# Two-layer decoder with gated linear attention, masked attention, routed experts and recurrence

A Trainium2 kernel in Tile, and a series of changes to it. Each change is traced through the code, then its result is given.

The kernel streams weight chunks into SBUF, splits each into a rounded high part and a residual, and forms products on the Tensor engine as sums over those parts. PSUM is drawn from four tags, `psA` to `psD`, with two one-bank slots each. In the first mixer, projections wait as closures in the list `todo`, and `fill(n, m)` runs n of them, each followed by m entries of the list `side`, which holds the top-k selection steps. A closure's reads and writes enter the program where `fill` calls it, so the fill counts decide whether a result is written before its reader. Semaphores then follow from the recorded reads and writes, with PSUM tracked by bank.

## The inputs

The reference program's inputs, by name, type and shape:

~~~text
x: float32 [1, 256, 1024]
g_mix: float32 [1, 1024]
w_in: float32 [1, 1024, 5432]
w_alpha2: float32 [1, 16, 256]
b_alpha: float32 [1, 256]
g_gla: float32 [1, 128]
w_br_gla: float32 [1, 512, 1024]
g_q: float32 [1, 64]
g_k: float32 [1, 64]
rel_bias: float32 [32, 8]
w_br_att: float32 [1, 512, 1024]
w_out: float32 [1, 1024, 1024]
g_ffn: float32 [1, 1024]
w_rg: float32 [1, 1024, 4]
b_rg: float32 [1, 4]
w_re: float32 [1, 1024, 32]
b_re: float32 [1, 32]
w_gate: float32 [1, 32, 1024, 128]
w_up: float32 [1, 32, 1024, 128]
w_down: float32 [1, 32, 128, 1024]
ffn1_pre_g_2: float32 [2, 1024]
ffn1_w_gate_2: float32 [2, 1024, 2816]
ffn1_w_up_2: float32 [2, 1024, 2816]
ffn1_w_down_2: float32 [2, 2816, 1024]
ffn1_post_g_2: float32 [2, 1024]
mix_pre_g_2: float32 [2, 1024]
mix_post_g_2: float32 [2, 1024]
ffn2_pre_g_2: float32 [2, 1024]
ffn2_w_gate_2: float32 [2, 1024, 2816]
ffn2_w_up_2: float32 [2, 1024, 2816]
ffn2_w_down_2: float32 [2, 2816, 1024]
ffn2_post_g_2: float32 [2, 1024]
rg_w_in_2: float32 [1, 1024, 2688]
rg_conv_w_2: float32 [1, 4, 1344]
rg_conv_b_2: float32 [1, 1344]
rg_w_a_2: float32 [1, 16, 84, 84]
rg_b_a_2: float32 [1, 1344]
rg_w_x_2: float32 [1, 16, 84, 84]
rg_b_x_2: float32 [1, 1344]
rg_lambda_2: float32 [1, 1344]
rg_w_out_2: float32 [1, 1344, 1024]
kv_norm_g_2: float32 [1024]
w_kv_2: float32 [1024, 2048]
w_fgate_2: float32 [1024, 16]
b_fgate_2: float32 [16]
attn_w_q_2: float32 [1, 1024, 1024]
attn_w_o_2: float32 [1, 1024, 1024]
~~~

## The kernel

This version passes the check below. Parts that the changes do not touch are left out, as marked.

~~~python
import math
from contextlib import ExitStack
import numpy as np
import concourse.bass as bass
import concourse.tile as tile
from concourse import mybir
F32 = mybir.dt.float32
FR = mybir.dt.float32r
I32 = mybir.dt.int32
ALU = mybir.AluOpType
AF = mybir.ActivationFunctionType
AX = mybir.AxisListType
PSUM = bass.MemoryType.PSUM
D = 1024
T = 256
FF = 2816
NJ = FF // 256
RNN = 1344
RT = 11
RP = RT * 128
BLK = 84
FA = (2, 2)
TAIL = {('ffn1', 0): 4, ('ffn2', 0): 4, ('ffn1', 1): 3, ('ffn2', 1): 4}
EPS = 1e-6
NEG = -1.0e30
FILL = -3.0e38
MARK = -3.3e38
PAIRS = [(m, k) for m in range(RT) for k in range(RT)
         if any(b * BLK < min(RNN, m * 128 + 128) and (b + 1) * BLK > m * 128
                and b * BLK < min(RNN, k * 128 + 128) and (b + 1) * BLK > k * 128
                for b in range(RNN // BLK))]
SP = np.cumsum([0, 256, 256, 512, 512, 16, 512, 512, 512, 256, 32, 8, 1024, 1024])
(QA, KA, VA, RA, ALR, QB, KB, VB, QI, KI, WI, GA, GB) = [int(v) for v in SP[:-1]]
def _cols(w, c0, n=256):
    return w.reshape(8, 128, -1)[:, :, c0:c0 + n].transpose(1, 0, 2).reshape(128, -1)
def _rows(w, r0, nk):
    return w[r0:r0 + 128 * nk].reshape(nk, 128, -1).transpose(1, 0, 2).reshape(128, -1)
def _rows4(w, c0):
    return w.reshape(4, 128, 1024)[:, :, c0:c0 + 512].transpose(1, 0, 2).reshape(128, -1)
def _bucket():
    rel = np.arange(-255, 257)
    n = np.abs(rel)
    nf = np.maximum(n, 1).astype(np.float32)
    large = 8 + (np.log(nf / np.float32(8)) / np.float32(math.log(16)) * np.float32(8)).astype(np.int32)
    large = np.minimum(large, 15)
    return np.where(rel > 0, 16, 0) + np.where(n < 8, n, large)
def constants():
# ... lines 48 to 61 left out
    ]
    cst = np.ascontiguousarray(np.concatenate([np.asarray(a, np.float32) for a in parts], 1))
    oh = np.ascontiguousarray((np.arange(32)[:, None] == _bucket()[None, :]).astype(np.float32))
    return cst, oh, np.eye(128, dtype=np.float32)
C_ID, C_LT, C_TS, C_TI, C_CI, C_CA, C_AD, C_IO, C_ON, C_W4, C_W8, C_GO = (
    0, 128, 256, 384, 512, 514, 642, 770, 1282, 1410, 1414, 1422)
BG = ['g_mix', 'g_ffn', 'kv_norm_g_2'] + [f'{n}{l}' for l in range(2) for n in (
    'ffn1_pre_g_2', 'ffn1_post_g_2', 'mix_pre_g_2', 'mix_post_g_2', 'ffn2_pre_g_2', 'ffn2_post_g_2')]
def pack(i):
    i = {k: np.asarray(v) for k, v in i.items()}
    w = i['w_in'][0]
    z = lambda *s: np.zeros(s, np.float32)
    ch = []
    for j in range(2):
# ... lines 76 to 79 left out
    ch.append(_cols(misc, 0))
    for c0, n in ((KA, 1), (VA, 2), (QA, 1), (RA, 2), (QB, 2), (KB, 2)):
        for j in range(n):
            ch.append(_cols(w, c0 + 256 * j))
    for nm, c0 in (('w_br_gla', GA), ('w_br_att', GB)):
        for j in range(4):
            ch.append(_cols(w, c0 + 256 * j))
        for j in range(2):
            ch.append(_rows4(i[nm][0], 512 * j))
# ... lines 89 to 95 left out
    def ffn(n, l):
        g, u, d = (i[f'{n}_w_{s}_2'][l] for s in ('gate', 'up', 'down'))
        for j in range(NJ):
            ch.append(_cols(g, 256 * j))
            ch.append(_cols(u, 256 * j))
            if 2 <= j < NJ + 2 - TAIL[n, l]:
                ch.append(_rows(d, 256 * (j - 2), 2))
        for j in range(NJ - TAIL[n, l], NJ):
            ch.append(_rows(d, 256 * j, 2))
# ... lines 105 to 113 left out
    for m, k in PAIRS:
        for s, ww in enumerate((wa, wx)):
            t = z(128, 128)
            for b in range(RNN // BLK):
                lo, hi = b * BLK, (b + 1) * BLK
                k0, k1 = max(lo, k * 128), min(hi, k * 128 + 128)
                m0, m1 = max(lo, m * 128), min(hi, m * 128 + 128)
                if k0 < k1 and m0 < m1:
                    t[k0 - k * 128:k1 - k * 128, m0 - m * 128:m1 - m * 128] = ww[b, k0 - lo:k1 - lo, m0 - lo:m1 - lo]
# ... lines 123 to 139 left out
    ffn('ffn2', 1)
    cst, oh, idn = constants()
    def rt(v):
        v = v.reshape(-1, RNN)
        v = np.concatenate([v, z(v.shape[0], RP - RNN)], 1)
        return v.reshape(-1, RT, 128).transpose(2, 0, 1).reshape(128, -1)
# ... lines 146 to 149 left out
    out = {
# ... lines 151 to 153 left out
        'gc': np.stack([i['g_gla'][0], np.tile(i['g_q'][0], 2), np.tile(i['g_k'][0], 2)], 1),
# ... lines 155 to 161 left out
def build(tc, A, out, dbg=None, stop=None, lookback=(5, 8, 8)):
    nc = tc.nc
    dbg = dbg or (lambda name, ap: None)
    with ExitStack() as ctx:
        _build(tc, nc, A, out, dbg, stop, lookback, ctx)
def _build(tc, nc, A, out, dbg, stop, wbufs, ctx):
    E = ctx.enter_context
    V, S, G, PE = nc.vector, nc.scalar, nc.gpsimd, nc.tensor
    cp = E(tc.tile_pool(name="cp", bufs=1))
    mm = E(tc.tile_pool(name="mm", bufs=2, space=PSUM))
    wr = E(tc.tile_pool(name="wr", bufs=wbufs[0]))
    wh = E(tc.tile_pool(name="wh", bufs=wbufs[1]))
    wl = E(tc.tile_pool(name="wl", bufs=wbufs[2]))
    sm = E(tc.tile_pool(name="sm", bufs=4))
    tp = E(tc.tile_pool(name="tp", bufs=3))
    gp = E(tc.tile_pool(name="gp", bufs=2))
    xp = E(tc.tile_pool(name="xp", bufs=1))
    dr = E(tc.tile_pool(name="dr", bufs=1, space=bass.MemoryType.DRAM))
    def pm(tag="A"):
        return mm.tile([128, 512], F32, name="ps" + tag)
    def wide(tag):
        return [pm(tag), pm(tag)]
    def half(tag="half"):
        return tp.tile([128, 512], F32, name=tag, bufs={"half": 3, "hA": 4, "hC": 4}[tag])
    def accs2():
        return [[pm("C"), pm("C")], [pm("D"), pm("D")]]
    def bcast_rows(ap, n):
        return bass.AP(tensor=ap.tensor, offset=ap.offset, ap=[[0, 128], [1, n]])
    ci = [0]
    class Chunk:
        def __init__(self, nk, eng="AVAV", pool=None):
# ... lines 193 to 196 left out
            for q in range(2):
                hi = (pool or wh).tile([128, 1024], FR, name="hi")
                lo = (pool or wl).tile([128, 1024], FR, name="lo")
                rq = wr.tile([128, 1024], F32, name="raw")
# ... lines 201 to 206 left out
                self.t.append(tuple(z.rearrange("p (k n) -> p k n", k=self.per) for z in (hi, lo)))
        def at(self, k, c0, n):
            return tuple(z[:, k % self.per, c0:c0 + n] for z in self.t[k // self.per])
    class Plain:
        def __init__(self, hi, lo):
            self.t = (hi, lo)
        def at(self, k, c0, n):
            return tuple(z[:, k, c0:c0 + n] for z in self.t)
    def split(hi, lo, src):
        S.copy(hi, src)
        V.tensor_tensor(lo, src, hi.bitcast(F32), op=ALU.subtract)
    def mm3(o, a, b, first, last):
        PE.matmul(o, a[0], b[0], start=first, stop=False)
        PE.matmul(o, a[0], b[1], start=False, stop=False)
        PE.matmul(o, a[1], b[0], start=False, stop=last)
    def mmf(o, a, b, first=True, last=True):
        PE.matmul(o, a, b, start=first, stop=last)
    def turn(o, a, eye):
        if eye is idt:
            PE.transpose(o, a, idt)
        else:
            mmf(o, a, eye)
    def ix(w, *s):
        return tuple(q[s] for q in w)
    h = cp.tile([128, 2, D], F32, name="h")
    xr = A['x'].rearrange("(a p) d -> p a d", p=128)
    idt = cp.tile([128, 128], F32, name="idt")
    nc.sync.dma_start(h[:, 0], xr[:, 0])
    cst = cp.tile([128, A['cst'].shape[1]], F32, name="cst")
    mhalf = cp.tile([128, 8], F32, name="mhalf")
    V.memset(mhalf, -0.5)
    S.activation(sm.tile([128, 8], F32, name="m8"), mhalf, AF.Square)
    flip = cst[:, C_ID:C_ID + 128]
    ones = cst[:, C_ON:C_ON + 128]
    def gain(name):
        t = gp.tile([128, D], F32, name="g")
        nc.sync.dma_start(t, bcast_rows(A['bg'][BG.index(name):BG.index(name) + 1], D))
        return t
    def rsq(y, v, n):
        G.tensor_tensor(y, v, mhalf[:, 0:n], op=ALU.pow)
    def rstd(parts, mul=1.0, meanwhile=lambda j: None):
        ss = sm.tile([128, 2], F32, name="ss")
        v = sm.tile([128, 1], F32, name="v")
        y = sm.tile([128, 1], F32, name="y")
        for j, p_ in enumerate(parts):
            junk = tp.tile([128, 512], F32, name="junk", bufs=1)
            S.activation(junk, p_, AF.Square, accum_out=ss[:, j:j + 1])
            if j == 0:
                V.tensor_scalar(v, ss[:, 0:1], mul / D, mul * EPS, op0=ALU.mult, op1=ALU.add)
            else:
                V.scalar_tensor_tensor(v, ss[:, 1:2], mul / D, v, op0=ALU.mult, op1=ALU.add)
                rsq(y, v, 1)
            meanwhile(j)
        return y
    def transpose_split(src, dst, tt, k0, ptag="B"):
        p = pm(ptag)
        p4 = p.rearrange("p (k t) -> p k t", k=4)
        for k in range(4):
            PE.transpose(p4[:, k], src[:, k * 128:k * 128 + 128], idt)
        s = (slice(None), slice(k0, k0 + 4), slice(tt * 128, tt * 128 + 128))
        split(dst[0][s], dst[1][s], p4)
    def hnorm(tt):
        return rstd([h[:, tt, 0:512], h[:, tt, 512:1024]])
    def pre_a(tt, gb, r=None):
        parts = []
        for hf in range(2):
            s = slice(hf * 512, hf * 512 + 512)
            o = half()
            V.tensor_tensor(o, h[:, tt, s], gb[:, s], op=ALU.mult)
            parts.append(o)
        r = r or hnorm(tt)
        V.tensor_scalar(parts[0], parts[0], r, None, op0=ALU.mult)
        S.activation(parts[1], parts[1], AF.Copy, scale=r)
        return parts, r
    def pre_b(tt, parts, dst, ptag="B"):
        for hf in range(2):
            transpose_split(parts[hf], dst, tt, hf * 4, ptag)
    def pre(tt, gb, dst):
        pre_b(tt, pre_a(tt, gb)[0], dst)
    def newx(n="x"):
        return xp.tile([128, 8, T], FR, name=n + "h"), xp.tile([128, 8, T], FR, name=n + "l")
    def ws(o, W, c0, x, nk=8):
        for k in range(nk):
            mm3(o, W.at(k, c0, 128), ix(x, slice(None), k), k == 0, k == nk - 1)
    def ts(o, x, tt, W, c0, n, nk=8):
        for k0 in range(0, nk, 4):
            for a, b in ((0, 0), (0, 1), (1, 0)):
                for k in range(k0, k0 + 4):
                    mmf(o, x[a][:, k, tt * 128:tt * 128 + 128], W.at(k, c0, n)[b], a + b + k == 0,
                        a == 1 and k == nk - 1)
    def kchunk(eng="AVAV"):
        return Chunk(8, eng)
    def attend_a(qT_, kT_, g4, qt, bias, op, add=None):
        nk = 128 * (qt + 1)
        ps = [pm("A").rearrange("p (a k) -> p a k", a=2) for _ in range(2)]
        for a in range(2):
            for pq in range(2):
                r0 = 64 * pq
                mmf(ps[pq][:, a, 0:nk], qT_[r0:r0 + 64, g4 * 2 + a, qt * 128:qt * 128 + 128],
                    kT_[r0:r0 + 64, g4 * 2 + a, 0:nk])
        out = []
        for pq in range(2):
            lg = half(("hA", "hC")[pq]).rearrange("p (a k) -> p a k", a=2)[:, :, 0:nk]
            mx = sm.tile([128, 2], F32, name="mx2")
            sr = sm.tile([128, 2], F32, name="sr2")
            for a in range(2):
                V.tensor_tensor_reduce(out=lg[:, a], in0=ps[pq][:, a, 0:nk], in1=bias(pq, a), scale=1.0, scalar=FILL,
                                       op0=op, op1=ALU.max, accum_out=mx[:, a:a + 1])
            if add is None:
                V.tensor_scalar(mx, mx, -1.0, None, op0=ALU.mult)
            else:
                V.tensor_tensor(mx, mx, add(pq), op=ALU.add)
                V.scalar_tensor_tensor(mx, mx, -1.0, add(pq), op0=ALU.mult, op1=ALU.add)
            for a in range(2):
                S.activation(lg[:, a], lg[:, a], AF.Exp, bias=mx[:, a:a + 1], accum_out=sr[:, a:a + 1])
            V.reciprocal(sr, sr)
            for a in range(2):
# ... lines 324 to 326 left out
    def attend_b(lgs, v, g4, qt, out_split, eye, tag="C"):
        nk = 128 * (qt + 1)
        po_ = pm(tag)
        PT = []
        for pq in range(2):
            p = pm("B")
            for kt in range(qt + 1):
                for j in range(2):
                    turn(p[:, (kt * 2 + j) * 128:(kt * 2 + j) * 128 + 128], lgs[pq][:, j, kt * 128:kt * 128 + 128], eye)
            t = half(("hA", "hC")[pq])
            S.copy(t[:, 0:2 * nk], p[:, 0:2 * nk])
            PT.append(t)
        for a in range(2):
            for kt in range(qt + 1):
                for pq in range(2):
                    hh = g4 * 4 + 2 * a + pq
                    r0 = 64 * pq
                    mmf(po_[r0:r0 + 64, a * 128:a * 128 + 128], v[:, kt, hh * 64:hh * 64 + 64],
                        PT[pq][:, (kt * 2 + a) * 128:(kt * 2 + a) * 128 + 128], kt == 0, kt == qt)
        s = (slice(None), slice(g4 * 2, g4 * 2 + 2), slice(qt * 128, qt * 128 + 128))
        split(out_split[0][s], out_split[1][s], po_[:, 0:256].rearrange("p (a q) -> p a q", a=2))
    par = cp.tile([128, A['par'].shape[1]], F32, name="par")
    bs = cp.tile([128, 52], F32, name="bs")
    wrt = cp.tile([128, 8, 36], F32, name="wrt")
    wfh = cp.tile([128, 8, 16], FR, name="wfh")
    wfl = cp.tile([128, 8, 16], FR, name="wfl")
    gb = gain('g_mix')
    nc.sync.dma_start(idt, A['idn'])
    X = newx()
    pre(0, gb, X)
    def late_params():
        nc.scalar.dma_start(wrt.rearrange("p k n -> p (k n)"), A['wr'])
        nc.scalar.dma_start(par, A['par'])
        t = half()[:, 0:128]
        nc.scalar.dma_start(t, A['wf'])
        split(wfh, wfl, t.rearrange("p (k n) -> p k n", k=8))
    with ExitStack() as fctx:
        FE = fctx.enter_context
        fb = FE(tc.tile_pool(name="fb", bufs=1))
        ft = FE(tc.tile_pool(name="ft", bufs=2))
        sb_ = FE(tc.tile_pool(name="sb", bufs=1))
        prod = sb_.tile([128, 8, T], F32, name="prod")
        vb = gp.tile([128, D], F32, name="g").rearrange("p (a n) -> p a n", a=2)
        lctx = ExitStack()
        lb = lctx.enter_context(tc.tile_pool(name="lb", bufs=1))
        todo, side = [], []
        def fill(n=1, m=0):
            for _ in range(n):
                if todo:
                    todo.pop(0)()
                for _ in range(m):
                    if side:
                        side.pop(0)()
        def add_ts(nj, tag, done):
            W, ps = [], []
            for tt in range(2):
                for j in range(nj):
                    def f(tt=tt, j=j):
                        if tt == 0:
                            W.append(kchunk("AVAP"))
                        if j == 0 and (nj == 2 or tt == 0):
                            ps.append(pm(tag))
                        c0 = (j if nj == 2 else tt) * 256
                        ts(ps[-1][:, c0:c0 + 256], X, tt, W[j], 0, 256)
                        if j == nj - 1:
                            done(tt, ps[-1])
                    todo.append(f)
        def add_ws(tag, done):
            st = []
            for m in range(2):
                def f(m=m):
                    if m == 0:
                        st.extend((kchunk(), pm(tag)))
                    ws(st[1][:, m * T:m * T + T], st[0], m * 128, X)
                    if m == 1:
                        done(st[1])
                todo.append(f)
        add_ts(2, "D", lambda tt, p: S.copy(vb[:, tt], p))
        gc = fb.tile([128, 3], F32, name="gc")
        rel = fb.tile([32, 8], F32, name="rel")
        ohb = half("hA")[0:32]
        wal = lb.tile([32, 256], F32, name="wal")
        fill()
        nc.sync.dma_start(h[:, 1], xr[:, 1])
        fill()
        for t, u in ((cst, A['cst']), (bs, bcast_rows(A['bs'], 52)), (gc, A['gc']), (rel, A['rel']), (ohb, A['oh']),
                     (wal, A['wal'])):
            nc.sync.dma_start(t, u)
        late = [todo.pop(0), todo.pop(0)]
        pre(1, gb, X)
        qi = fb.tile([128, 2, T], F32, name="qi")
        add_ws("A", lambda p: S.copy(qi.rearrange("p m t -> p (m t)"), p))
        fill(2)
        kiT = fb.tile([128, T], F32, name="kiT")
        aw = fb.tile([64, T], F32, name="aw")
        V.memset(aw[0:32], 1.0)
        def misc(p):
            S.copy(kiT, p[:, 0:T])
            S.copy(aw[0:16], p[0:16, T:2 * T])
            S.activation(aw[32:64], p[32:64, T:2 * T], AF.Copy, scale=1.0 / 16.0)
        add_ws("A", misc)
        fill(2)
        V.tensor_scalar(gc[:, 1:2], gc[:, 1:2], 0.125, None, op0=ALU.mult)
        todo.extend(late)
        ka = lb.tile([128, 512], F32, name="ka")
        kaps = []
        add_ts(1, "A", lambda tt, p: kaps.append(p))
        va = gp.tile([128, D], F32, name="g").rearrange("p (a n) -> p a n", a=2)
        add_ts(2, "D", lambda tt, p: S.copy(va[:, tt], p))
        qaT = fb.tile([128, 2, T], F32, name="qaT")
        add_ws("D", lambda p: S.activation(qaT.rearrange("p a t -> p (a t)"), p, AF.Copy, scale=0.125))
        sr = []
        def swish(tt, p):
            th = half("hC")
            S.activation(th, p, AF.Tanh, scale=0.5)
            V.scalar_tensor_tensor(th, th, 1.0, p, op0=ALU.add, op1=ALU.mult)
            sr.append(th)
        add_ts(2, "D", swish)
        nrm = {}
        def normed(nm):
            def f(tt, p):
                sq = half("hA")
                S.activation(sq, p, AF.Square)
                s8 = sm.tile([128, 8], F32, name="s8")
                y8 = sm.tile([128, 8], F32, name="y8")
                V.tensor_reduce(s8, sq.rearrange("p (a d) -> p a d", a=8), axis=AX.X, op=ALU.add)
                V.tensor_scalar(s8, s8, 1.0 / 64, EPS, op0=ALU.mult, op1=ALU.add)
                rsq(y8, s8, 8)
                qf = half("hA")
                V.tensor_tensor(qf.rearrange("p (a d) -> p a d", a=8), p.rearrange("p (a d) -> p a d", a=8),
                                y8.rearrange("p (a o) -> p a o", o=1).to_broadcast([128, 8, 64]), op=ALU.mult)
                nrm[nm, tt] = qf
            return f
        add_ts(2, "A", normed("q"))
        add_ts(2, "A", normed("k"))
        def add_gates(get):
            for j in range(4):
                add_ws("D", lambda p, j=j: S.activation(
                    get()[:, 2 * j:2 * j + 2].rearrange("p a t -> p (a t)"), p, AF.Tanh, scale=0.5))
        def add_branch(src, done):
            WB = []
            for j in range(2):
                for m2 in range(2):
                    def f(j=j, m2=m2):
                        if m2 == 0:
                            WB.append(Chunk(4))
                        p = pm("D")
                        for m in range(2):
                            ws(p[:, m * T:m * T + T], WB[j], (m2 * 2 + m) * 128, src, nk=4)
                        done(slice(j * 4 + m2 * 2, j * 4 + m2 * 2 + 2), p)
                    todo.append(f)
        def flat(t, s):
            return t[:, s].rearrange("p a t -> p (a t)")
        yT = (fb.tile([128, 4, T], FR, name="yh"), fb.tile([128, 4, T], FR, name="yl"))
        add_gates(lambda: prod)
        add_branch(yT, lambda s, p: V.scalar_tensor_tensor(flat(prod, s), flat(prod, s), 1.0, p, op0=ALU.add,
                                                           op1=ALU.mult))
        pz = pm("C")
        for tt in range(2):
            mmf(pz[:, tt * 256:tt * 256 + 256], aw[0:32, tt * 128:tt * 128 + 128], wal)
        e = half("hC")
        ls = half("hC")
        S.activation(e, pz, AF.Abs)
        S.activation(e, e, AF.Exp, scale=-1.0)
        S.activation(e, e, AF.Ln, bias=ones[:, 0:1])
        V.scalar_tensor_tensor(ls, pz, 0.0, e, op0=ALU.min, op1=ALU.subtract)
        fill()
        wiT = []
        for tt in range(2):
            p = pm("B")
            PE.transpose(p[:, 0:32], aw[32:64, tt * 128:tt * 128 + 128], idt[32:64, 32:64])
            w_ = fb.tile([128, 8], F32, name=f"wi{tt}")
            V.tensor_copy(w_, p[:, 0:8])
            wiT.append(w_)
        d1 = dr.tile([8, 512], F32, name="d1")
        p = pm("B")
        mmf(p[0:8], rel, ohb)
        bv = half("hA")[0:8]
        S.copy(bv, p[0:8])
        nc.gpsimd.dma_start(d1, bv)
        mb, mneg = [], []
        for qt in range(2):
            nk = 128 * (qt + 1)
            sc = ft.tile([128, 256], F32, name="q", bufs=4)[:, 0:nk]
            for hp in range(4):
                p = pm("AB"[hp % 2]).rearrange("p (a k) -> p a k", a=2)
                for a in range(2):
                    hh = hp + 4 * a
                    r0 = 32 * hp
                    mmf(p[:, a, 0:nk], qi[r0:r0 + 32, hh // 4, qt * 128:qt * 128 + 128], kiT[r0:r0 + 32, 0:nk])
                rl = half("hA").rearrange("p (a k) -> p a k", a=2)
                S.activation(rl[:, :, 0:nk], p[:, :, 0:nk], AF.Relu)
                for a in range(2):
                    hh = hp + 4 * a
                    if hh == 0:
                        V.tensor_scalar(sc, rl[:, a, 0:nk], wiT[qt][:, 0:1], None, op0=ALU.mult)
                    else:
                        V.scalar_tensor_tensor(sc, rl[:, a, 0:nk], wiT[qt][:, hh:hh + 1], sc, op0=ALU.mult, op1=ALU.add)
                if hp % 2:
                    fill()
            V.tensor_tensor(sc[:, nk - 128:nk], sc[:, nk - 128:nk], cst[:, C_AD:C_AD + 128], op=ALU.add)
            dbg(f'sc{qt}', sc)
            m_ = ft.tile([128, 256], F32, name="q", bufs=4)[:, 0:nk]
            def top(sc=sc):
                m8 = sm.tile([128, 8], F32, name="m8")
                V.max(out=m8, in_=sc)
                V.match_replace(out=sc, in_to_replace=m8, in_values=sc, imm_value=MARK)
            side.extend([top] * 8)
            side.append(lambda sc=sc, m_=m_: V.tensor_scalar(m_, sc, -3.2e38, NEG, op0=ALU.is_gt, op1=ALU.mult))
            mneg.append(m_)
        dec = lb.tile([128, 2, 4], F32, name="dec")
        ps, pd = pm("C"), pm("B")
        for tt in range(2):
            mmf(ps[:, tt * 256:tt * 256 + 256], cst[:, C_LT:C_LT + 128], ls[:, tt * 256:tt * 256 + 256])
            for hp in range(2):
                mmf(pd[:, hp * 4 + tt * 2:hp * 4 + tt * 2 + 2], ls[:, tt * 256 + hp * 128:tt * 256 + hp * 128 + 128],
                    cst[:, C_CI:C_CI + 2])
        e2 = half("hC")
        S.activation(e2, ps, AF.Exp, scale=1.0 / 16)
        S.activation(dec.rearrange("p a c -> p (a c)"), pd[:, 0:8], AF.Exp, scale=1.0 / 16)
        V.tensor_tensor(ka, kaps[0], e2, op=ALU.mult)
        fill(4, 2)
        St = []
        for c2 in range(2):
            p = pm("A")
            for c in range(2 * c2, 2 * c2 + 2):
                r0 = 64 * (c % 2)
                q = p[:, (c % 2) * 256:(c % 2) * 256 + 256]
                for hh in range(4):
                    mmf(q[64 * (hh % 2):64 * (hh % 2) + 64, (hh // 2) * 128:(hh // 2) * 128 + 128],
                        ka[r0:r0 + 64, c2 * 256 + hh * 64:c2 * 256 + hh * 64 + 64],
                        va[r0:r0 + 64, c2, hh * 128:hh * 128 + 128])
                St.append(lb.tile([128, 2, 128], F32, name="St", bufs=4))
                for hp in range(2):
                    if c == 0:
                        V.tensor_copy(St[c][:, hp], q[:, hp * 128:hp * 128 + 128])
                    else:
                        V.scalar_tensor_tensor(St[c][:, hp], St[c - 1][:, hp], dec[:, hp, c:c + 1],
                                               q[:, hp * 128:hp * 128 + 128], op0=ALU.mult, op1=ALU.add)
        fill(6, 2)
        pe = [pm("C"), pm("C")]
        for c in range(4):
            for pq in range(2):
                for a in range(2):
                    mmf(pe[pq][64 * (c % 2):64 * (c % 2) + 64, (c // 2) * 256 + a * 128:(c // 2) * 256 + a * 128 + 128],
                        qaT[64 * pq:64 * pq + 64, a, c * 64:c * 64 + 64], St[c][64 * pq:64 * pq + 64, a])
        of = []
        for pq in range(2):
            s4 = sm.tile([128, 4], F32, name="s4")
            y4 = sm.tile([128, 4], F32, name="y4")
            sq = half("hC")
            S.activation(sq, pe[pq], AF.Square)
            V.tensor_reduce(s4, sq.rearrange("p (a d) -> p a d", a=4), axis=AX.X, op=ALU.add)
# ... lines 580 to 587 left out
            of.append(sq)
        fill(2, 2)
        for tt in range(2):
            p = pm("C")
# ... lines 592 to 595 left out
            s = (slice(None), slice(0, 4), slice(tt * 128, tt * 128 + 128))
            S.activation(yT[0][s], p4, AF.Copy, scale=gc[:, 0:1])
            V.scalar_tensor_tensor(yT[1][s], p4, gc[:, 0:1], yT[0][s].bitcast(F32), op0=ALU.mult, op1=ALU.subtract)
        lctx.close()
        gbt = FE(tc.tile_pool(name="sg", bufs=1)).tile([128, 8, T], F32, name="gbt")
        add_gates(lambda: gbt)
        while side:
            side.pop(0)()
        for qt in range(2):
            nk = 128 * (qt + 1)
            p = pm("B")
            mmf(p[:, 0:nk], flip, mneg[qt])
            m_ = fb.tile([128, nk], F32, name=f"mb{qt}")
            S.copy(m_, p[:, 0:nk])
            mb.append(m_)
        qT, kT = [fb.tile([128, 4, T], F32, name=nm + "T") for nm in "qk"]
        def spin(nm, tt):
            qf = nrm[nm, tt]
            p2 = pm("B")
            for k in range(4):
                turn(p2[:, k * 128:k * 128 + 128], qf[:, k * 128:k * 128 + 128], flip if nm == "q" else idt)
            S.activation((qT if nm == "q" else kT)[:, :, tt * 128:tt * 128 + 128], p2.rearrange("p (k t) -> p k t", k=4),
                         AF.Copy, scale=gc[:, 1:2] if nm == "q" else gc[:, 2:3])
        atT = (fb.tile([128, 4, T], FR, name="ath"), fb.tile([128, 4, T], FR, name="atl"))
        order = ((0, 0), (0, 1), (1, 0), (1, 1))
        lgs = {}
        def biases(qt, g4):
            nk = 128 * (qt + 1)
            bts = []
            for pq in range(2):
                bt = ft.tile([128, 2, 256], F32, name="bt")[:, :, 0:nk]
# ... lines 627 to 632 left out
        def at_a(i):
            bts = biases(*order[i])
            lgs[i] = attend_a(qT, kT, order[i][1], order[i][0], lambda pq, a: bts[pq][:, a], ALU.add)
        def at_b(i):
            attend_b(lgs[i], vb, order[i][1], order[i][0], atT, flip)
        fill(2)
        spin("q", 0)
        fill(2)
        spin("q", 1)
        fill(2)
        spin("k", 0)
        fill(2)
        spin("k", 1)
        for f, i in ((at_a, 0), (at_a, 1), (at_b, 0), (at_a, 2), (at_b, 1), (at_a, 3), (at_b, 2), (at_b, 3)):
            fill(FA[f is at_b])
            f(i)
        dbg('atT', atT[0].bitcast(F32))
        mx = newx()
        def mixed(s, p):
            t, x0, x1 = flat(gbt, s), flat(mx[0], s), flat(mx[1], s)
            V.scalar_tensor_tensor(t, t, 1.0, p, op0=ALU.add, op1=ALU.mult)
            V.tensor_tensor(t, t, flat(prod, s), op=ALU.add)
            S.activation(x0, t, AF.Copy, scale=0.5)
            V.scalar_tensor_tensor(x1, t, 0.5, x0.bitcast(F32), op0=ALU.mult, op1=ALU.subtract)
        add_branch(atT, mixed)
        fill(len(todo))
        dbg('mixed', mx[0].bitcast(F32))
    late_params()
    bh = cp.tile([128, 22], F32, name="bh")
    nsp = cp.tile([128, 2, 11], F32, name="nsp")
    with ExitStack() as mctx:
        ME = mctx.enter_context
        mp = ME(tc.tile_pool(name="mp", bufs=1))
        mt = ME(tc.tile_pool(name="mt", bufs=2))
        gb = gain('g_ffn')
        xs = (mp.tile([128, 2, D], FR, name="xsh"), mp.tile([128, 2, D], FR, name="xsl"))
        oh = mp.tile([128, 2, 4], F32, name="oh")
        wi = mp.tile([128, 2, 8], F32, name="wi")
        po = accs2()
        WO = [Chunk(2) for _ in range(4)]
        def w_out(tt, k0, k1):
            for nh in range(2):
                for k in range(k0, k1):
                    mm3(po[tt][nh], ix(mx, slice(None), k, slice(tt * 128, tt * 128 + 128)),
                        WO[k // 2].at(k % 2, nh * 512, 512), k == 0, k == 7)
                if k1 == 8:
                    s = slice(nh * 512, nh * 512 + 512)
                    V.tensor_tensor(h[:, tt, s], po[tt][nh], h[:, tt, s], op=ALU.add)
        def first_max(v, n, w0, o, mval):
            q = mt.tile([128, 8], F32, name="fq")
            qm = sm.tile([128, 1], F32, name="fm")
            V.tensor_reduce(mval, v, axis=AX.X, op=ALU.max)
            V.scalar_tensor_tensor(q[:, 0:n], v, mval, cst[:, w0:w0 + n], op0=ALU.is_equal, op1=ALU.mult)
            V.tensor_reduce(qm, q[:, 0:n], axis=AX.X, op=ALU.max)
            V.tensor_scalar(o, q[:, 0:n], qm, None, op0=ALU.is_equal)
        def col(nm):
            return sm.tile([128, 1], F32, name=nm)
        def route(tt):
# ... lines 691 to 707 left out
            L = mt.tile([128, 36], F32, name="L")
# ... lines 709 to 717 left out
        def weigh(tt, L, gm):
# ... lines 719 to 721 left out
            ex = mt.tile([128, 4], F32, name="ex")
            S.activation(ex, L[:, 0:4], AF.Exp, bias=ng, accum_out=gs)
            el = mt.tile([128, 8], F32, name="el")
# ... lines 725 to 727 left out
            o1 = mt.tile([128, 8], F32, name="o1")
            o2 = mt.tile([128, 8], F32, name="o2")
# ... lines 730 to 750 left out
        rk = mp.tile([128, 2], F32, name="rk")
        for tt in range(2):
# ... lines 753 to 757 left out
            t4 = mt.tile([128, 4], F32, name="t4")
            V.tensor_tensor(t4, p[:, 0:4], oh[:, tt], op=ALU.mult)
            V.tensor_reduce(rk[:, tt:tt + 1], t4, axis=AX.X, op=ALU.add)
        def choose(g0, first_slot):
            r_ = rk
            if first_slot:
                r_ = mt.tile([128, 2], F32, name="rk2")
                V.tensor_scalar(r_, rk, -float(first_slot), None, op0=ALU.add)
            sel = mt.tile([128, 2, 256], FR, name="sel")
# ... lines 767 to 769 left out
            return sel, [tuple(mt.tile([128, 8, 128], FR, name=n, bufs=3) for n in ("xgh", "xgl")) for _ in range(2)]
# ... lines 771 to 780 left out
        def weights_of(sel, g):
            cb = mt.tile([128, 8], F32, name="cb")
            p = pm("B")
            for tt in range(2):
                mmf(p[:, 0:8], sel[:, tt, g * 128:g * 128 + 128].bitcast(F32), wi[:, tt], tt == 0, tt == 1)
            V.tensor_copy(cb, p[:, 0:8])
            return cb
        def slots_of(sel, g):
            sT = mt.tile([128, 2, 128], FR, name="sT")
            p = pm("B")
            for tt in range(2):
                PE.transpose(p[:, tt * 128:tt * 128 + 128], sel[:, tt, g * 128:g * 128 + 128].bitcast(F32), idt)
            S.copy(sT, p[:, 0:256].rearrange("p (a t) -> p a t", a=2))
            return sT
        def gate(p, cb, e):
            t = mt.tile([128, 128], F32, name="sgm")
            S.activation(t, p[:, 0:128], AF.Silu)
            V.scalar_tensor_tensor(t, t, cb[:, e:e + 1], p[:, 128:256], op0=ALU.mult, op1=ALU.mult)
            return t
        def turned_split(t):
            p = pm("B")
            PE.transpose(p[:, 0:128], t, idt)
            hd = (mt.tile([128, 128], FR, name="hdh"), mt.tile([128, 128], FR, name="hdl"))
            split(hd[0], hd[1], p[:, 0:128])
            return hd
        def halves(ya):
            yg = [tuple(half(n).bitcast(FR) for n in ("hA", "hC")) for _ in range(2)]
            for nh in range(2):
                split(*yg[nh], ya[nh])
            return yg
        def scatter(yg, sT, tt, nh):
            s = slice(nh * 512, nh * 512 + 512)
            p = pm("B")
            for q in range(2):
                mmf(p, sT[:, tt], yg[nh][q], q == 0, q == 1)
            V.tensor_tensor(h[:, tt, s], p, h[:, tt, s], op=ALU.add)
# ... lines 817 to 823 left out
        nmax = mp.tile([128, 1], F32, name="nmax")
        nint = mp.tile([128, 1], I32, name="nint")
# ... lines 826 to 829 left out
        e = mp.tile([128, 11], F32, name="le")
        s_ = mp.tile([128, 11], F32, name="ls")
        s2 = mp.tile([128, 11], F32, name="ls2")
        po = mp.tile([128, 11], F32, name="lpo")
# ... lines 834 to 851 left out
        DW = None
        def finish(ya, e, hd, DW):
            for nh in range(2):
                mm3(ya[nh], hd, DW.at(e % 2, nh * 512, 512), e == 0, e == 7)
        for g in range(4):
# ... lines 857 to 861 left out
            for e in range(8):
                GU = Chunk(8, "AVAP")
                if e % 2 == 0:
                    DW = Chunk(2, "AVAP")
# ... lines 866 to 883 left out
                def put(i, ya=ya, sT=sT, yg=[]):
                    if not yg:
                        yg.extend(halves(ya))
                    scatter(yg, sT, i // 2, i % 2)
# ... lines 888 to 893 left out
        def quarter_chunk(c, q):
            raw = half()
            nc.sync.dma_start(raw, A['ws'][c][:, q * 512:q * 512 + 512])
            w = tuple(half(n).bitcast(FR) for n in ("hA", "hC"))
            split(*w, raw)
            return w
# ... lines 900 to 929 left out
        def gained(hf):
            t.append(half())
            V.tensor_tensor(t[hf], accs[hf], gq[:, hf * 512:hf * 512 + 512], op=ALU.mult)
# ... lines 933 to 937 left out
    def flush():
        while pend:
            pend.pop()()
    def begin(gb, X, one, two, r=(None, None)):
        p0, r0 = pre_a(0, gb, r[0])
        pre_b(0, p0, X)
        flush()
        one()
        p1, r1 = pre_a(1, gb, r[1])
        two()
        pre_b(1, p1, X)
        return r0, r1
    def ts_a(Ws, X, tt, scale=1.0, tag="A"):
        p = pm(tag)
        for q in range(2):
            ts(p[:, q * 256:q * 256 + 256], X, tt, Ws[q], 0, 256)
        t = half("hA")
        S.activation(t, p, AF.Copy, scale=scale)
        return t
    def ts_b(t, tt, dst):
        p = pm("B")
        for k in range(4):
            PE.transpose(p[:, k * 128:k * 128 + 128], t[:, k * 128:k * 128 + 128], idt)
        dst(tt, p)
    def turned(gb, X, put, eng="AVAV", scale=1.0):
        Ws = [[], []]
        t = {}
        def a(c, tt, tag="A"):
            if not Ws[c]:
                Ws[c].extend([kchunk(eng), kchunk(eng)])
            t[c, tt] = ts_a(Ws[c], X, tt, scale, tag)
        def b(c, tt):
            ts_b(t[c, tt], tt, lambda tt, p: put(c, tt, p))
# ... lines 971 to 973 left out
    def down_pair(accs, tt, hid, DW, first, last):
        for f, nh in (((0, 0), (1, 0), (0, 1), (1, 1)) if last else ((0, 0), (0, 1), (1, 0), (1, 1))):
            mm3(accs[tt][nh], ix(hid, slice(None), f, slice(tt * 128, tt * 128 + 128)),
                DW.at(f, nh * 512, 512), first and f == 0, last and f == 1)
    def ffn(n, l, r=(None, None), nd=4):
        with ExitStack() as c2:
            hp = c2.enter_context(tc.tile_pool(name="hp", bufs=2))
            wd = c2.enter_context(tc.tile_pool(name="wd", bufs=nd or 1))
            gb, gq = gain(f'{n}_pre_g_2{l}'), gain(f'{n}_post_g_2{l}')
            X = newx()
# ... lines 984 to 987 left out
            def dn(j, tts=(0, 1)):
                if dw[j] is None:
                    dw[j] = Chunk(2, pool=wd if nd and j < NJ - 2 else None)
                for tt in tts:
                    down_pair(accs, tt, hid[j], dw[j], j == 0, j == NJ - 1)
            def newhid(j):
                hid[j] = (hp.tile([128, 2, T], FR, name="hh", bufs=4), hp.tile([128, 2, T], FR, name="hl", bufs=4))
            def gu_a(j, tt):
# ... lines 996 to 1001 left out
                t = hp.tile([128, 256], F32, name="hs")
# ... lines 1003 to 1005 left out
            def gu_b(j, tt):
                p = pm("B")
                for f in range(2):
                    PE.transpose(p[:, f * 128:f * 128 + 128], hs[j, tt][:, f * 128:f * 128 + 128], idt)
                s = (slice(None), slice(None), slice(tt * 128, tt * 128 + 128))
                split(hid[j][0][s], hid[j][1][s], p[:, 0:256].rearrange("p (f t) -> p f t", f=2))
            def gu_ws(j):
# ... lines 1013 to 1022 left out
                t = hp.tile([128, 512], F32, name="hs")
# ... lines 1024 to 1064 left out
    def lru(l):
        with ExitStack() as c2:
# ... lines 1067 to 1069 left out
            X = newx()
            lt = c2.enter_context(tc.tile_pool(name="lt", bufs=50))
            def tile_(dt=F32):
                return lt.tile([128, T], dt, name="t")
            rec, rs, ge, aa, th, sq = ([None] * RT for _ in range(6))
            cur = [None, -1]
            def intile(i):
                if cur[1] != i // 2:
                    cur[0], cur[1] = kchunk("AVAP" if i < RT else "VVVP"), i // 2
                return cur[0], (i % 2) * 128
            raw = [tile_() for _ in range(8)]
            def put(c, tt, p):
                for f in range(4):
                    (S.copy if f % 2 else V.tensor_copy)(raw[4 * c + f][:, tt * 128:tt * 128 + 128],
                                                         p[:, f * 128:f * 128 + 128])
# ... lines 1085 to 1107 left out
            def gate_in(m):
                j = (m + 1) // 2
                if m % 2 or m == 0:
                    banks[j] = pm("CDCDAB"[j])
                W, c0 = intile(RT + m)
                ws(banks[j][:, (m + 1) % 2 * T:(m + 1) % 2 * T + T], W, c0, X)
# ... lines 1114 to 1138 left out
            def after(a, b):
                tc.add_manual_dep(b.ins, a.ins.name,
                                  mybir.DependencyInfo(mybir.DependencyClass.NoSync, mybir.DependencyReason.DATA),
                                  reason="one activation table at a time")
# ... lines 1143 to 1176 left out
    with ExitStack() as actx:
        kp = actx.enter_context(tc.tile_pool(name="kp", bufs=1))
        K_ = kp.tile([128, 8, T], F32, name="K")
        Vv = kp.tile([128, 2, D], F32, name="Vv")
        bf = kp.tile([16, 1], F32, name="bf")
        nc.scalar.dma_start(bf, bass.AP(tensor=A['bs'].tensor, offset=A['bs'].offset + 36, ap=[[1, 16], [1, 1]]))
        cq = kp.tile([128, 2, 16], F32, name="cq")
        cT = kp.tile([16, T], F32, name="cT")
        d3 = dr.tile([16, T], F32, name="d3")
        xk = ExitStack()
        xkp = xk.enter_context(tc.tile_pool(name="xk", bufs=1))
        gb = gain('kv_norm_g_2')
        X = (xkp.tile([128, 8, T], FR, name="kxh"), xkp.tile([128, 8, T], FR, name="kxl"))
        def vproj(c, tt):
            if not Ws[c]:
                Ws[c].extend([kchunk(), kchunk()])
            p = pm("AB"[c])
            for q in range(2):
                ts(p[:, q * 256:q * 256 + 256], X, tt, Ws[c][q], 0, 256)
            S.copy(Vv[:, tt, c * 512:c * 512 + 512], p)
# ... lines 1197 to 1199 left out
        for r_ in rk_:
            t = kp.tile([128, 1], F32, name=f"rkv{len(rkv)}")
# ... lines 1202 to 1209 left out
        z = kp.tile([16, T], F32, name="fz")
        e = kp.tile([16, T], F32, name="fe")
# ... lines 1212 to 1223 left out
        for j in range(4):
            W = kchunk()
# ... lines 1226 to 1231 left out
        with ExitStack() as c2:
            ap_ = c2.enter_context(tc.tile_pool(name="ap", bufs=1))
            at = c2.enter_context(tc.tile_pool(name="at", bufs=2))
            gb, gq = gain('mix_pre_g_21'), gain('mix_post_g_21')
            X = newx()
            qT = ap_.tile([128, 8, T], F32, name="aq")
            def put(c, tt, p):
                S.copy(qT[:, 4 * c:4 * c + 4, tt * 128:tt * 128 + 128], p.rearrange("p (k t) -> p k t", k=4))
            ta, tb = turned(gb, X, put, scale=0.125)
            tb(1, 0)
            oT = (ap_.tile([128, 8, T], FR, name="oh"), ap_.tile([128, 8, T], FR, name="ol"))
            cm = cst[:, C_CA:C_CA + 128].rearrange("p (o k) -> p o k", o=1).to_broadcast([128, 4, 128])
            accs = accs2()
            WO = [None] * 4
            def heads(hg, qt):
                nk = 128 * (qt + 1)
                ck = at.tile([128, 4, nk], F32, name=f"ck{qt}")
# ... lines 1249 to 1251 left out
                def c_of(pq):
                    return cq[:, qt, hg * 4 + pq:hg * 4 + 4:2]
                lgs = attend_a(qT, K_, hg, qt, lambda pq, a: ck[:, a * 2 + pq], ALU.subtract, c_of)
                return lgs, Vv, hg, qt, oT, idt, "D"
            def w_o(j, tt):
                if WO[j] is None:
                    WO[j] = Chunk(2)
                for f in range(2):
                    k = 2 * j + f
                    for nh in range(2):
                        mm3(accs[tt][nh], ix(oT, slice(None), k, slice(tt * 128, tt * 128 + 128)),
                            WO[j].at(f, nh * 512, 512), k == 0, k == 7)
# ... lines 1264 to 1287 left out
def kernel(**inputs):
# ... lines 1289 to 1292 left out
    A = {k[3:-5]: nc.dram_tensor(k, v.shape, mybir.dt.from_np(v.dtype), kind="ExternalInput").ap()
         for k, v in arrays.items()}
    out = nc.dram_tensor("out_0_dram", (T, D), F32, kind="ExternalOutput").ap()
# ... lines 1296 to 1300 left out
~~~

## The check

Each version is built for the chip and then run in the instruction-level simulator with its race detector on. The run must end, and the outputs must be finite and agree with the reference within bounds. A version can fail by a data race (a PSUM bank conflict among them), a semaphore race, a deadlock, NaN or inf, wrong values, a read of memory that it has not written, or a refusal by the build. The simulator fills memory that was never written with NaN and refuses most reads of bytes that still belong to an earlier tile. Tile gives a tile its slot at its first write; tiles of one tag take their slots in the order in which the code first writes them, while other ready work may be reordered; a deadlock over slots is found when the kernel is built.

## Change 1, to the kernel above

~~~diff
--- before.py
+++ after.py
@@ -20,6 +20,7 @@
 RP = RT * 128
 BLK = 84
 FA = (2, 2)
+FB = (3, 0, 1, 0)
 TAIL = {('ffn1', 0): 4, ('ffn2', 0): 4, ('ffn1', 1): 3, ('ffn2', 1): 4}
 EPS = 1e-6
 NEG = -1.0e30
@@ -377,13 +378,13 @@
                 for _ in range(m):
                     if side:
                         side.pop(0)()
-        def add_ts(nj, tag, done):
+        def add_ts(nj, tag, done, eng="AVAP"):
             W, ps = [], []
             for tt in range(2):
                 for j in range(nj):
                     def f(tt=tt, j=j):
                         if tt == 0:
-                            W.append(kchunk("AVAP"))
+                            W.append(kchunk(eng))
                         if j == 0 and (nj == 2 or tt == 0):
                             ps.append(pm(tag))
                         c0 = (j if nj == 2 else tt) * 256
@@ -401,7 +402,7 @@
                     if m == 1:
                         done(st[1])
                 todo.append(f)
-        add_ts(2, "D", lambda tt, p: S.copy(vb[:, tt], p))
+        add_ts(2, "D", lambda tt, p: S.copy(vb[:, tt], p), "AVAV")
         gc = fb.tile([128, 3], F32, name="gc")
         rel = fb.tile([32, 8], F32, name="rel")
         ohb = half("hA")[0:32]
@@ -504,6 +505,18 @@
         bv = half("hA")[0:8]
         S.copy(bv, p[0:8])
         nc.gpsimd.dma_start(d1, bv)
+        fill(FB[0])
+        dec = lb.tile([128, 2, 4], F32, name="dec")
+        ps, pd = pm("C"), pm("B")
+        for tt in range(2):
+            mmf(ps[:, tt * 256:tt * 256 + 256], cst[:, C_LT:C_LT + 128], ls[:, tt * 256:tt * 256 + 256])
+            for hp in range(2):
+                mmf(pd[:, hp * 4 + tt * 2:hp * 4 + tt * 2 + 2], ls[:, tt * 256 + hp * 128:tt * 256 + hp * 128 + 128],
+                    cst[:, C_CI:C_CI + 2])
+        e2 = half("hC")
+        S.activation(e2, ps, AF.Exp, scale=1.0 / 16)
+        S.activation(dec.rearrange("p a c -> p (a c)"), pd[:, 0:8], AF.Exp, scale=1.0 / 16)
+        V.tensor_tensor(ka, kaps[0], e2, op=ALU.mult)
         mb, mneg = [], []
         for qt in range(2):
             nk = 128 * (qt + 1)
@@ -529,40 +542,30 @@
             m_ = ft.tile([128, 256], F32, name="q", bufs=4)[:, 0:nk]
             def top(sc=sc):
                 m8 = sm.tile([128, 8], F32, name="m8")
-                V.max(out=m8, in_=sc)
+                with tc.issue_after(anchor.ins):
+                    V.max(out=m8, in_=sc)
                 V.match_replace(out=sc, in_to_replace=m8, in_values=sc, imm_value=MARK)
             side.extend([top] * 8)
             side.append(lambda sc=sc, m_=m_: V.tensor_scalar(m_, sc, -3.2e38, NEG, op0=ALU.is_gt, op1=ALU.mult))
             mneg.append(m_)
-        dec = lb.tile([128, 2, 4], F32, name="dec")
-        ps, pd = pm("C"), pm("B")
-        for tt in range(2):
-            mmf(ps[:, tt * 256:tt * 256 + 256], cst[:, C_LT:C_LT + 128], ls[:, tt * 256:tt * 256 + 256])
+        fill(FB[3])
+        St, up = [], [pm("A"), pm("A")]
+        for c in (0, 2, 1, 3):
+            r0 = 64 * (c % 2)
+            for hh in range(4):
+                c0 = (c // 2) * 256 + (hh // 2) * 128
+                mmf(up[c % 2][64 * (hh % 2):64 * (hh % 2) + 64, c0:c0 + 128],
+                    ka[r0:r0 + 64, (c // 2) * 256 + hh * 64:(c // 2) * 256 + hh * 64 + 64],
+                    va[r0:r0 + 64, c // 2, hh * 128:hh * 128 + 128])
+        for c in range(4):
+            St.append(lb.tile([128, 2, 128], F32, name="St", bufs=4))
             for hp in range(2):
-                mmf(pd[:, hp * 4 + tt * 2:hp * 4 + tt * 2 + 2], ls[:, tt * 256 + hp * 128:tt * 256 + hp * 128 + 128],
-                    cst[:, C_CI:C_CI + 2])
-        e2 = half("hC")
-        S.activation(e2, ps, AF.Exp, scale=1.0 / 16)
-        S.activation(dec.rearrange("p a c -> p (a c)"), pd[:, 0:8], AF.Exp, scale=1.0 / 16)
-        V.tensor_tensor(ka, kaps[0], e2, op=ALU.mult)
-        fill(4, 2)
-        St = []
-        for c2 in range(2):
-            p = pm("A")
-            for c in range(2 * c2, 2 * c2 + 2):
-                r0 = 64 * (c % 2)
-                q = p[:, (c % 2) * 256:(c % 2) * 256 + 256]
-                for hh in range(4):
-                    mmf(q[64 * (hh % 2):64 * (hh % 2) + 64, (hh // 2) * 128:(hh // 2) * 128 + 128],
-                        ka[r0:r0 + 64, c2 * 256 + hh * 64:c2 * 256 + hh * 64 + 64],
-                        va[r0:r0 + 64, c2, hh * 128:hh * 128 + 128])
-                St.append(lb.tile([128, 2, 128], F32, name="St", bufs=4))
-                for hp in range(2):
-                    if c == 0:
-                        V.tensor_copy(St[c][:, hp], q[:, hp * 128:hp * 128 + 128])
-                    else:
-                        V.scalar_tensor_tensor(St[c][:, hp], St[c - 1][:, hp], dec[:, hp, c:c + 1],
-                                               q[:, hp * 128:hp * 128 + 128], op0=ALU.mult, op1=ALU.add)
+                q = up[c % 2][:, (c // 2) * 256 + hp * 128:(c // 2) * 256 + hp * 128 + 128]
+                if c == 0:
+                    anchor = V.tensor_copy(St[c][:, hp], q)
+                else:
+                    V.scalar_tensor_tensor(St[c][:, hp], St[c - 1][:, hp], dec[:, hp, c:c + 1], q,
+                                           op0=ALU.mult, op1=ALU.add)
         fill(6, 2)
         pe = [pm("C"), pm("C")]
         for c in range(4):
~~~

The change moves the decay and `ka` work ahead of the score loop, sets fill counts through `FB`, rebuilds the state update around two `up` banks, and queues each `V.max` behind `anchor`. Two things are to be checked: whether the fills complete `kaps[0]` and `va` before their readers, and whether matmuls from different row halves of `ka` never write one `up` bank unordered.

`todo` starts with the two `late` entries of `vb`, then two for `kaps`, then four for `va`. The `fill()` before `wiT` runs one entry. `fill(FB[0])` runs three: the last of `vb` and both of `kaps`, which write columns 0-255 and 256-511 of one bank. `V.tensor_tensor(ka, kaps[0], e2, op=ALU.mult)` follows, so all 512 columns it reads are written. The score loop calls `fill()` at `hp` 1 and 3 for two `qt`, four entries, and these are the four of `va`. `fill(FB[3])` adds none, and none is missing.

`up` is two `pm("A")` tiles, and `psA` has two slots, so there are two banks. Rows start at `r0 = 64 * (c % 2)` and the bank is `up[c % 2]`: chunks 0 and 2 send rows 0-63 to `up[0]`, chunks 1 and 3 send rows 64-127 to `up[1]`. Each bank sees one row tile, and its two chunks write disjoint columns.

The first `side` pop is in `fill(6, 2)`, after `anchor` is bound, and `anchor` reads nothing that `top` writes.

Verdict: it passes the check.

Result: the version passed the check.

## Change 2, to the kernel above

~~~diff
--- before.py
+++ after.py
@@ -20,6 +20,7 @@
 RP = RT * 128
 BLK = 84
 FA = (2, 2)
+FB = (2, 0, 1, 3)
 TAIL = {('ffn1', 0): 4, ('ffn2', 0): 4, ('ffn1', 1): 3, ('ffn2', 1): 4}
 EPS = 1e-6
 NEG = -1.0e30
@@ -355,10 +356,10 @@
     X = newx()
     pre(0, gb, X)
     def late_params():
-        nc.scalar.dma_start(wrt.rearrange("p k n -> p (k n)"), A['wr'])
-        nc.scalar.dma_start(par, A['par'])
+        nc.sync.dma_start(wrt.rearrange("p k n -> p (k n)"), A['wr'])
+        nc.sync.dma_start(par, A['par'])
         t = half()[:, 0:128]
-        nc.scalar.dma_start(t, A['wf'])
+        nc.sync.dma_start(t, A['wf'])
         split(wfh, wfl, t.rearrange("p (k n) -> p k n", k=8))
     with ExitStack() as fctx:
         FE = fctx.enter_context
@@ -377,13 +378,13 @@
                 for _ in range(m):
                     if side:
                         side.pop(0)()
-        def add_ts(nj, tag, done):
+        def add_ts(nj, tag, done, eng="AVAP"):
             W, ps = [], []
             for tt in range(2):
                 for j in range(nj):
                     def f(tt=tt, j=j):
                         if tt == 0:
-                            W.append(kchunk("AVAP"))
+                            W.append(kchunk(eng))
                         if j == 0 and (nj == 2 or tt == 0):
                             ps.append(pm(tag))
                         c0 = (j if nj == 2 else tt) * 256
@@ -401,7 +402,7 @@
                     if m == 1:
                         done(st[1])
                 todo.append(f)
-        add_ts(2, "D", lambda tt, p: S.copy(vb[:, tt], p))
+        add_ts(2, "D", lambda tt, p: S.copy(vb[:, tt], p), "AVAV")
         gc = fb.tile([128, 3], F32, name="gc")
         rel = fb.tile([32, 8], F32, name="rel")
         ohb = half("hA")[0:32]
@@ -504,6 +505,18 @@
         bv = half("hA")[0:8]
         S.copy(bv, p[0:8])
         nc.gpsimd.dma_start(d1, bv)
+        fill(FB[0])
+        dec = lb.tile([128, 2, 4], F32, name="dec")
+        ps, pd = pm("C"), pm("B")
+        for tt in range(2):
+            mmf(ps[:, tt * 256:tt * 256 + 256], cst[:, C_LT:C_LT + 128], ls[:, tt * 256:tt * 256 + 256])
+            for hp in range(2):
+                mmf(pd[:, hp * 4 + tt * 2:hp * 4 + tt * 2 + 2], ls[:, tt * 256 + hp * 128:tt * 256 + hp * 128 + 128],
+                    cst[:, C_CI:C_CI + 2])
+        e2 = half("hC")
+        S.activation(e2, ps, AF.Exp, scale=1.0 / 16)
+        S.activation(dec.rearrange("p a c -> p (a c)"), pd[:, 0:8], AF.Exp, scale=1.0 / 16)
+        V.tensor_tensor(ka, kaps[0], e2, op=ALU.mult)
         mb, mneg = [], []
         for qt in range(2):
             nk = 128 * (qt + 1)
@@ -522,8 +535,7 @@
                         V.tensor_scalar(sc, rl[:, a, 0:nk], wiT[qt][:, 0:1], None, op0=ALU.mult)
                     else:
                         V.scalar_tensor_tensor(sc, rl[:, a, 0:nk], wiT[qt][:, hh:hh + 1], sc, op0=ALU.mult, op1=ALU.add)
-                if hp % 2:
-                    fill()
+                fill(FB[1 + hp % 2])
             V.tensor_tensor(sc[:, nk - 128:nk], sc[:, nk - 128:nk], cst[:, C_AD:C_AD + 128], op=ALU.add)
             dbg(f'sc{qt}', sc)
             m_ = ft.tile([128, 256], F32, name="q", bufs=4)[:, 0:nk]
@@ -534,18 +546,7 @@
             side.extend([top] * 8)
             side.append(lambda sc=sc, m_=m_: V.tensor_scalar(m_, sc, -3.2e38, NEG, op0=ALU.is_gt, op1=ALU.mult))
             mneg.append(m_)
-        dec = lb.tile([128, 2, 4], F32, name="dec")
-        ps, pd = pm("C"), pm("B")
-        for tt in range(2):
-            mmf(ps[:, tt * 256:tt * 256 + 256], cst[:, C_LT:C_LT + 128], ls[:, tt * 256:tt * 256 + 256])
-            for hp in range(2):
-                mmf(pd[:, hp * 4 + tt * 2:hp * 4 + tt * 2 + 2], ls[:, tt * 256 + hp * 128:tt * 256 + hp * 128 + 128],
-                    cst[:, C_CI:C_CI + 2])
-        e2 = half("hC")
-        S.activation(e2, ps, AF.Exp, scale=1.0 / 16)
-        S.activation(dec.rearrange("p a c -> p (a c)"), pd[:, 0:8], AF.Exp, scale=1.0 / 16)
-        V.tensor_tensor(ka, kaps[0], e2, op=ALU.mult)
-        fill(4, 2)
+        fill(FB[3], 2)
         St = []
         for c2 in range(2):
             p = pm("A")
~~~

The change moves the decay and `ka` work ahead of the score loop, sets the fill counts through `FB`, and issues the `late_params` loads from the sync queue. Two things are to be checked: whether all four quarters of `va` are written before the state matmuls read them, and whether both halves of `kaps[0]` are written before the multiply into `ka` reads them.

`todo` holds two `vb` entries, two for `kaps`, four for `va`, then two for `qaT`. The `fill()` before `wiT` runs one, `fill(FB[0])` two, the score loop four (one at each odd `hp`), and `fill(FB[3], 2)` three. That is ten before the state matmuls. The `va` entries are numbers five to eight, so both `S.copy(va[:, tt], p)` stand before their readers.

The `kaps` entries are numbers three and four. With `nj` 1, `ps.append(pm(tag))` happens only at `tt == 0`, and `c0` is `tt * 256`: one bank, filled in two halves. Only three entries have run when `V.tensor_tensor(ka, kaps[0], e2, op=ALU.mult)` is written. `kaps[0]` exists, because `done` appended it, but columns 256-511 have no writer yet. Entry four comes at `hp` 1 of the score loop, so it is a write after that read and the multiply does not wait for it.

The slot served an earlier `psA` tile, such as the `qi` or `misc` projection, and those columns still belong to it. The read is refused; on a chip `ka` for chunks 2 and 3 would be built from stale sums.

Verdict: it reads memory that it has not written, or goes out of bounds.

Result: the version read memory that it had not written, or went out of bounds.

~~~text
RuntimeError: Attempt to read data for psum tensor psA_482 (id: 13) accessed memory that's potentially conflicting with
  - psA_274 (line 182, 
~~~

## Change 3, to the kernel above

~~~diff
--- before.py
+++ after.py
@@ -20,6 +20,7 @@
 RP = RT * 128
 BLK = 84
 FA = (2, 2)
+FB = (3, 0, 1, 0)
 TAIL = {('ffn1', 0): 4, ('ffn2', 0): 4, ('ffn1', 1): 3, ('ffn2', 1): 4}
 EPS = 1e-6
 NEG = -1.0e30
@@ -355,10 +356,10 @@
     X = newx()
     pre(0, gb, X)
     def late_params():
-        nc.scalar.dma_start(wrt.rearrange("p k n -> p (k n)"), A['wr'])
-        nc.scalar.dma_start(par, A['par'])
+        nc.sync.dma_start(wrt.rearrange("p k n -> p (k n)"), A['wr'])
+        nc.sync.dma_start(par, A['par'])
         t = half()[:, 0:128]
-        nc.scalar.dma_start(t, A['wf'])
+        nc.sync.dma_start(t, A['wf'])
         split(wfh, wfl, t.rearrange("p (k n) -> p k n", k=8))
     with ExitStack() as fctx:
         FE = fctx.enter_context
@@ -377,13 +378,13 @@
                 for _ in range(m):
                     if side:
                         side.pop(0)()
-        def add_ts(nj, tag, done):
+        def add_ts(nj, tag, done, eng="AVAP"):
             W, ps = [], []
             for tt in range(2):
                 for j in range(nj):
                     def f(tt=tt, j=j):
                         if tt == 0:
-                            W.append(kchunk("AVAP"))
+                            W.append(kchunk(eng))
                         if j == 0 and (nj == 2 or tt == 0):
                             ps.append(pm(tag))
                         c0 = (j if nj == 2 else tt) * 256
@@ -401,7 +402,7 @@
                     if m == 1:
                         done(st[1])
                 todo.append(f)
-        add_ts(2, "D", lambda tt, p: S.copy(vb[:, tt], p))
+        add_ts(2, "D", lambda tt, p: S.copy(vb[:, tt], p), "AVAV")
         gc = fb.tile([128, 3], F32, name="gc")
         rel = fb.tile([32, 8], F32, name="rel")
         ohb = half("hA")[0:32]
@@ -504,6 +505,18 @@
         bv = half("hA")[0:8]
         S.copy(bv, p[0:8])
         nc.gpsimd.dma_start(d1, bv)
+        fill(FB[0])
+        dec = lb.tile([128, 2, 4], F32, name="dec")
+        ps, pd = pm("C"), pm("B")
+        for tt in range(2):
+            mmf(ps[:, tt * 256:tt * 256 + 256], cst[:, C_LT:C_LT + 128], ls[:, tt * 256:tt * 256 + 256])
+            for hp in range(2):
+                mmf(pd[:, hp * 4 + tt * 2:hp * 4 + tt * 2 + 2], ls[:, tt * 256 + hp * 128:tt * 256 + hp * 128 + 128],
+                    cst[:, C_CI:C_CI + 2])
+        e2 = half("hC")
+        S.activation(e2, ps, AF.Exp, scale=1.0 / 16)
+        S.activation(dec.rearrange("p a c -> p (a c)"), pd[:, 0:8], AF.Exp, scale=1.0 / 16)
+        V.tensor_tensor(ka, kaps[0], e2, op=ALU.mult)
         mb, mneg = [], []
         for qt in range(2):
             nk = 128 * (qt + 1)
@@ -522,8 +535,7 @@
                         V.tensor_scalar(sc, rl[:, a, 0:nk], wiT[qt][:, 0:1], None, op0=ALU.mult)
                     else:
                         V.scalar_tensor_tensor(sc, rl[:, a, 0:nk], wiT[qt][:, hh:hh + 1], sc, op0=ALU.mult, op1=ALU.add)
-                if hp % 2:
-                    fill()
+                fill(FB[1 + hp % 2])
             V.tensor_tensor(sc[:, nk - 128:nk], sc[:, nk - 128:nk], cst[:, C_AD:C_AD + 128], op=ALU.add)
             dbg(f'sc{qt}', sc)
             m_ = ft.tile([128, 256], F32, name="q", bufs=4)[:, 0:nk]
@@ -534,18 +546,7 @@
             side.extend([top] * 8)
             side.append(lambda sc=sc, m_=m_: V.tensor_scalar(m_, sc, -3.2e38, NEG, op0=ALU.is_gt, op1=ALU.mult))
             mneg.append(m_)
-        dec = lb.tile([128, 2, 4], F32, name="dec")
-        ps, pd = pm("C"), pm("B")
-        for tt in range(2):
-            mmf(ps[:, tt * 256:tt * 256 + 256], cst[:, C_LT:C_LT + 128], ls[:, tt * 256:tt * 256 + 256])
-            for hp in range(2):
-                mmf(pd[:, hp * 4 + tt * 2:hp * 4 + tt * 2 + 2], ls[:, tt * 256 + hp * 128:tt * 256 + hp * 128 + 128],
-                    cst[:, C_CI:C_CI + 2])
-        e2 = half("hC")
-        S.activation(e2, ps, AF.Exp, scale=1.0 / 16)
-        S.activation(dec.rearrange("p a c -> p (a c)"), pd[:, 0:8], AF.Exp, scale=1.0 / 16)
-        V.tensor_tensor(ka, kaps[0], e2, op=ALU.mult)
-        fill(4, 2)
+        fill(FB[3], 2)
         St = []
         for c2 in range(2):
             p = pm("A")
~~~

The change moves the decay and `ka` work ahead of the score loop, sets fill counts through `FB`, and issues the `late_params` loads from the sync queue. Two things are to be checked: whether the fills complete `kaps[0]` and `va` before their readers, and whether every `side` entry has run before the `flip` matmuls read `mneg`.

`todo` starts with two `vb` entries, two for `kaps`, four for `va`, two for `qaT`, four for `swish`. One runs at the `fill()` before `wiT`, and `fill(FB[0])` runs three more, ending with the second `kaps` entry. Both 256-column halves of that bank are written before `V.tensor_tensor(ka, kaps[0], e2, op=ALU.mult)`. `fill(FB[1 + hp % 2])` runs 0 at even and 1 at odd `hp`, four over two `qt`: the four `va` entries. `va` is whole before the state matmuls although `fill(FB[3], 2)` runs zero. `fill(6, 2)` then completes `qaT` and both `swish` tiles ahead of `pe`.

`side` receives nine entries for each `qt`, eight `top` and one that writes `m_`, so 18. `fill(FB[3], 2)` has an empty range and pops no side entry. `fill(6, 2)` pops 12 and `fill(2, 2)` pops 4, which makes 16. The last `top` and the second `m_` write remain, and `while side:` runs both before the loop with `mmf(p[:, 0:nk], flip, mneg[qt])`. Each `mneg[qt]` therefore has its writer recorded ahead of its reader, and that dependency orders the two engines.

Verdict: it passes the check.

Result: the version passed the check.

## Change 4, on top of change 3

~~~diff
--- before.py
+++ after.py
@@ -541,12 +541,13 @@
             m_ = ft.tile([128, 256], F32, name="q", bufs=4)[:, 0:nk]
             def top(sc=sc):
                 m8 = sm.tile([128, 8], F32, name="m8")
-                V.max(out=m8, in_=sc)
+                with tc.issue_after(anchor.ins):
+                    V.max(out=m8, in_=sc)
                 V.match_replace(out=sc, in_to_replace=m8, in_values=sc, imm_value=MARK)
             side.extend([top] * 8)
             side.append(lambda sc=sc, m_=m_: V.tensor_scalar(m_, sc, -3.2e38, NEG, op0=ALU.is_gt, op1=ALU.mult))
             mneg.append(m_)
-        fill(FB[3], 2)
+        fill(FB[3])
         St = []
         for c2 in range(2):
             p = pm("A")
@@ -557,10 +558,12 @@
                     mmf(q[64 * (hh % 2):64 * (hh % 2) + 64, (hh // 2) * 128:(hh // 2) * 128 + 128],
                         ka[r0:r0 + 64, c2 * 256 + hh * 64:c2 * 256 + hh * 64 + 64],
                         va[r0:r0 + 64, c2, hh * 128:hh * 128 + 128])
+            for c in range(2 * c2, 2 * c2 + 2):
+                q = p[:, (c % 2) * 256:(c % 2) * 256 + 256]
                 St.append(lb.tile([128, 2, 128], F32, name="St", bufs=4))
                 for hp in range(2):
                     if c == 0:
-                        V.tensor_copy(St[c][:, hp], q[:, hp * 128:hp * 128 + 128])
+                        anchor = V.tensor_copy(St[c][:, hp], q[:, hp * 128:hp * 128 + 128])
                     else:
                         V.scalar_tensor_tensor(St[c][:, hp], St[c - 1][:, hp], dec[:, hp, c:c + 1],
                                                q[:, hp * 128:hp * 128 + 128], op0=ALU.mult, op1=ALU.add)
~~~

The change queues each `V.max` behind `anchor`, drops the side count from `fill(FB[3])`, and issues both chunks' matmuls into `p` before either `St` update. Two things are to be checked: whether `anchor` is bound before any `top` runs, and whether matmuls from rows 0-63 and rows 64-127 of `ka` are kept from writing the bank of `p` at the same time.

`fill(FB[0])`, `fill(FB[1 + hp % 2])` and `fill(FB[3])` all have m = 0, so none pops `side`. The first pop is in `fill(6, 2)`, after the state loop, where `anchor` has been assigned at `c == 0`. That copy reads only `p`, so no circle forms with `V.max`.

For `c2` 0, `p` is one bank. Chunk 0 uses `ka` rows 0-63 as stationary operand and writes columns 0-255; chunk 1 uses rows 64-127 and writes columns 256-511. The `hh` 2 matmul in chunk 0 and the `hh` 0 matmul in chunk 1 both write partitions 0-63. In the version it starts from, the vector copies of chunk 0 stood between the two; with dependencies tracked by bank, chunk 1's writes waited for those reads, which waited for chunk 0.

Now all eight matmuls into `p` issue before any vector read of it. Both sides are Tensor engine writes, so no semaphore separates them. The Trainium skill's page "PSUM — Partial Sum Buffer" states that different row tiles writing one bank and quadrant together collide, and that software must order them. Disjoint columns do not help, so the two chunks race on the bank of `p`.

Verdict: it fails with a data race.

Result: the version failed with a data race.

~~~text
PsumBankConflict: PSUM bank conflict (core 0): PE WRITE(psA_730) and the earlier PE WRITE(psA_730) both use PSUM bank 4, partitions 0-31, and nothing orders them: the earlier instruction is PE instruction #382 and engine PE is only synchronized with PE instructions through #325. PSUM collision: two Tensor Engine matmuls from different row tiles (stationary operands at SBUF partitions 0 and 64, tiling mode 64x64) write the same PSUM bank quadrant (partitions 0-63 and 0-63) without ordering. The PE array runs different row tiles of one tiling mode concurrently; on trn2 this is NRT error 1004 (PSUM_COLLISION) at 4 or more fp32 columns per matmul and silently wrong sums at 1-2 columns. Order the two with a semaphore wait, or put them on different banks. (neuron-cc's scheduler fences such pairs, in a pass concourse does not run; Tile serializes the accesses to each PSUM bank.)
[cut]
~~~
